# A change to a kernel

A Trainium2 kernel in Tile. Each change is traced through the code before it is run; then its result is given, and at the end why.

## The inputs

From the reference program:

~~~python
D_MODEL = 1024
BATCH = 1
SEQ = 2048
DEPTH = 2
CHUNK = 64
MIX_WIDTH = D_MODEL
ATT_HEADS = 8
ATT_HEAD_DIM = 64
ATT_WIDTH = ATT_HEADS * ATT_HEAD_DIM
LEFT_CHUNKS = 8
BAND = (LEFT_CHUNKS + 1) * CHUNK
REL_CLIP = 256
RET_HEADS = 4
RET_HEAD_DIM = 128
RET_WIDTH = RET_HEADS * RET_HEAD_DIM
SPLIT_WIDTHS = (ATT_WIDTH, ATT_WIDTH, ATT_WIDTH, ATT_WIDTH,
                RET_WIDTH, RET_WIDTH, RET_WIDTH, RET_WIDTH)
IN_WIDTH = sum(SPLIT_WIDTHS)
EPS = 1e-6
ROPE_BASE = 10000.0
NEG_INF = -1e30
kernel_name = "hybrid_chunked_attn_retention"
_drawn_inputs = setup_inputs
def setup_inputs(seed: int = 0) -> dict:
    key = jax.random.key(seed)
    kx, kg, ki, ko, kb, kf = jax.random.split(key, 6)
    x = jax.random.normal(kx, (BATCH, SEQ, D_MODEL), jnp.float32)
    positions = jnp.arange(SEQ, dtype=jnp.int32)
    norm_gain = 1.0 + 0.02 * jax.random.normal(kg, (DEPTH, D_MODEL), jnp.float32)
    w_in = jax.random.normal(ki, (DEPTH, D_MODEL, IN_WIDTH), jnp.float32) * D_MODEL ** -0.5
    w_out = jax.random.normal(ko, (DEPTH, MIX_WIDTH, D_MODEL), jnp.float32) * MIX_WIDTH ** -0.5
    rel_bias = 0.1 * jax.random.normal(kb, (DEPTH, ATT_HEADS, 2 * REL_CLIP + 1), jnp.float32)
    final_gain = 1.0 + 0.02 * jax.random.normal(kf, (D_MODEL,), jnp.float32)
    return {"x": x, "positions": positions, "norm_gain": norm_gain, "w_in": w_in,
            "w_out": w_out, "rel_bias": rel_bias, "final_gain": final_gain}
def setup_inputs(seed=0):
    import zlib
    import numpy as np
    out = dict(_drawn_inputs(seed))
    spreads = {}
    factors = {'rel_bias': 8.0, 'final_gain': 2.703}
    for name, (base, spread) in spreads.items():
        noise = np.random.default_rng([zlib.crc32(name.encode()), seed]).standard_normal(out[name].shape)
        drawn = base * np.exp(spread * noise) if base else spread * noise
        out[name] = __import__('jax').numpy.asarray(drawn.astype(out[name].dtype))
    for name, factor in factors.items():
        out[name] = (out[name] * factor).astype(out[name].dtype)
    return out
~~~

## The kernel

This version passes the check below. Parts that the changes do not touch are left out, as marked.

~~~python
from contextlib import ExitStack
import concourse.bass as bass
import concourse.tile as tile
from concourse import mybir
from concourse.masks import make_identity
from concourse._compat import with_exitstack
F16 = mybir.dt.float16
BF16 = mybir.dt.bfloat16
F32 = mybir.dt.float32
I32 = mybir.dt.int32
AF = mybir.ActivationFunctionType
ALU = mybir.AluOpType
AX = mybir.AxisListType
PSUM = bass.MemoryType.PSUM
DRAM = bass.MemoryType.DRAM
P = 128
EPS = 1e-6
HALF_PI = 1.5707963267948966
RELW = 767
# ... lines 20 to 22 left out
def hybrid_trunk(ctx: ExitStack, tc: tile.TileContext, x, pos, gain, gcol, w_in, w_out, rel, fgain,
                 invf, dmask, dcol, out):
    nc = tc.nc
    SEQ, D = x.shape
    DEPTH = w_in.shape[0]
    KT = D // P
    NT = SEQ // P
    NS = SEQ // 512
    NSW = 4
    act, dve, pool, pe, sp = nc.scalar, nc.vector, nc.gpsimd, nc.tensor, nc.sync
    E = mybir.EngineType
    ctx.enter_context(tc.manual_schedule(engines={E.PE, E.Activation, E.DVE, E.Pool}))
    cp = ctx.enter_context(tc.tile_pool(name="cp", bufs=1))
    b1 = ctx.enter_context(tc.tile_pool(name="b1", bufs=1))
    b2 = ctx.enter_context(tc.tile_pool(name="b2", bufs=2))
    b3 = ctx.enter_context(tc.tile_pool(name="b3", bufs=3))
    hp = ctx.enter_context(tc.tile_pool(name="hp", bufs=NS))
    w4 = ctx.enter_context(tc.tile_pool(name="w4", bufs=4))
    gp = ctx.enter_context(tc.tile_pool(name="gp", bufs=5))
    dp = ctx.enter_context(tc.tile_pool(name="dp", bufs=1, space=DRAM))
    psD = ctx.enter_context(tc.tile_pool(name="psD", bufs=2, space=PSUM))
    psS = ctx.enter_context(tc.tile_pool(name="psS", bufs=1, space=PSUM))
    psR = ctx.enter_context(tc.tile_pool(name="psR", bufs=4, space=PSUM))
# ... lines 46 to 50 left out
    ident = cp.tile([P, P], F32, tag="ident", name="ident")
# ... lines 52 to 54 left out
    invf_sb = cp.tile([P, 1], F32, tag="invf", name="invf_sb")
    gsb = cp.tile([P, DEPTH * KT], F32, tag="gsb", name="gsb")
    dcs = cp.tile([P, 12], F32, tag="dcs", name="dcs")
    y_d = [dp.tile([P, D], F32, tag=f"y_d{t}", name=f"y_d{t}") for t in range(NT)]
    x_d = [dp.tile([P, D], F32, tag=f"x_d{t}", name=f"x_d{t}") for t in range(NT)]
    tab_d = [dp.tile([2, P, 512], F32, tag=f"tab{n}", name=f"tab{n}") for n in range(NS)]
    TWO_PI = 6.283185307179586
    P1 = TWO_PI * 4096.0
    PA, PB, PC, PD = 25600.0, 134.0, 1.921875, 84.0 / 16384.0
    PE_ = P1 - PA - PB - PC - PD
    QA = 6.28125
    QB = round((TWO_PI - QA) * 2.0 ** 21) / 2.0 ** 21
# ... lines 67 to 122 stand in the diff
        e = b2.tile([P, 1], I32, tag="p2e", name=f"e{nm}")
        s = b2.tile([P, 1], I32, tag="p2s", name=f"s{nm}", bufs=8)
        i = b2.tile([P, 1], I32, tag="p2i", name=f"i{nm}", bufs=24)
        dve.tensor_scalar(mx, mx, lo, None, op0=ALU.max)
        dve.tensor_scalar(e, mx.bitcast(I32), 0x7F800000, None, op0=ALU.bitwise_and)
        dve.tensor_scalar(i, e, float(14 << 23), None, op0=ALU.subtract)
        dve.tensor_scalar(s, e, -1.0, float(268 << 23), op0=ALU.mult, op1=ALU.add)
        return s.bitcast(F32), i.bitcast(F32)
    def norm_scale(sq, nm, ig=None, k=14):
        e = b2.tile([P, 1], I32, tag="p2e", name=f"e{nm}")
        s = b2.tile([P, 1], I32, tag="p2s", name=f"s{nm}", bufs=8)
        i = b2.tile([P, 1], I32, tag="p2i", name=f"i{nm}", bufs=24)
        dve.tensor_scalar(e, sq.bitcast(I32), 24, 23, op0=ALU.logical_shift_right, op1=ALU.logical_shift_left)
        dve.tensor_scalar(s, e, -1.0, float((190 + k) << 23), op0=ALU.mult, op1=ALU.add)
        dve.tensor_scalar(i, e, float((64 - k) << 23), None, op0=ALU.add)
        if ig is not None:
            dve.tensor_tensor(i.bitcast(F32), i.bitcast(F32), ig, op=ALU.mult)
        return s.bitcast(F32), i.bitcast(F32)
    gains = {}
    def gain_load(l):
        g = gains[l]
        g.b = cp.tile([P, D], F32, tag="gb", name=f"gb{l}")
        sp.dma_start(g.b, gain[l:l + 1, :].to_broadcast([P, D]))
    def gain_scale(l):
        g = gains[l] = St()
        m = b2.tile([P, KT], F32, tag="gsq", name=f"gsq{l}")
        ss = b2.tile([P, 1], F32, tag="gss", name=f"gss{l}")
        gk = gsb[:, l * KT:(l + 1) * KT]
        dve.tensor_tensor_reduce(out=m, in0=gk, in1=gk, scale=1.0, scalar=0.0, op0=ALU.mult, op1=ALU.add, accum_out=ss)
        ss = lowp(ss, f"g{l}")
        yield
        s_, i_ = norm_scale(allsum(ss, f"g{l}", 2.0 ** -60), f"g{l}", None, -1)
        g.i = b2.tile([P, 1], F32, tag="gi", name=f"gi{l}")
        g.m = b2.tile([P, 1], F32, tag="gm", name=f"gm{l}")
        g.e = b2.tile([P, 1], F32, tag="ge", name=f"ge{l}")
        dve.tensor_copy(g.i, i_)
        dve.scalar_tensor_tensor(out=g.m, in0=g.i, scalar=2.0 ** -20 / D, in1=g.i, op0=ALU.mult, op1=ALU.mult)
        dve.scalar_tensor_tensor(out=g.e, in0=g.i, scalar=2.0 ** -20 * EPS, in1=g.i, op0=ALU.mult, op1=ALU.mult)
        yield
    def mul_cols(tag, a, b, c, nm, bufs=4):
        t_ = b2.tile([P, 1], F32, tag=tag, name=f"{tag}{nm}", bufs=bufs)
        pool.tensor_scalar(t_, a, c, None, op0=ALU.mult)
        if b is not None:
            pool.tensor_tensor(t_, t_, b, op=ALU.mult)
# ... lines 167 to 181 stand in the diff
        if (l, n) not in hT:
# ... lines 183 to 195 stand in the diff
        else:
            act.activation(xt, xt, AF.Copy, scale=rs[:, 0:1])
# ... lines 198 to 207 stand in the diff
        yield
    def split_rows(xt, nm, rows=None):
        if rows is None:
            rows = (b2.tile([P, 1280], F16, tag="sc", name=f"rh{nm}")[:, 0:D],
                    b2.tile([P, 1280], F16, tag="pq", name=f"rl{nm}")[:, 0:D])
        act.activation(rows[0], xt, AF.Copy)
        dve.tensor_tensor(rows[1], xt, rows[0], op=ALU.subtract)
        return rows
# ... lines 216 to 229 stand in the diff
        v = src.rearrange("(k p) c -> p k c", p=P)
        if not halves:
            st = w4.tile([P, KT, P], F32, tag="w4", name=f"st{nm}")
            sp.dma_start(st, v)
            return [(st, 0, KT)]
        h = KT // 2
        st = [b2.tile([P, h, P], F32, tag=("rot2", "rot3")[i], name=f"st{nm}_{i}") for i in range(2)]
# ... lines 237 to 240 left out
    def sumsq(sts, nm, dst):
        m1 = b2.tile([P, len(sts)], F32, tag="m1", name=f"m1{nm}", bufs=4)
        for i, (st, k0, k1) in enumerate(sts):
            act.activation(st if dst is None else dst[:, k0:k1, :], st, AF.Square, accum_out=m1[:, i:i + 1])
        if len(sts) == 2:
            dve.tensor_tensor(m1[:, 0:1], m1[:, 0:1], m1[:, 1:2], op=ALU.add)
        return m1[:, 0:1]
    def lowp(m1, nm):
# ... lines 249 to 256 stand in the diff
        return m2
    def convert(sts, dh, dl, s_):
        for (st, k0, k1) in sts:
            act.activation(dh[:, k0:k1, :], st, AF.Copy, scale=s_[:, 0:1])
        yield
        for (st, k0, k1) in sts:
            dve.scalar_tensor_tensor(out=dl[:, k0:k1, :], in0=st, scalar=s_[:, 0:1], in1=dh[:, k0:k1, :],
                                     op0=ALU.mult, op1=ALU.subtract)
        yield
    class Grp:
        tdone = 0
        vdone = 0
    class Sections:
        def __init__(self, l, s, g, halves=False):
            g.msk = b2.tile([P, P], F32, tag="msk", name=f"msk{l}_{s}")
            sp.dma_start(g.msk, dmask[:, s, :])
            self.l, self.s, self.g, self.halves = l, s, g, halves
            self.nm = f"T{l}_{s}"
            self.sts, self.sq, self.iv, self.sv = [], [None] * 4, [None] * 4, [None] * 4
            g.h = b3.tile([P, 4, KT, P], F16, tag="wh", name=f"wh{self.nm}")
            g.l = b3.tile([P, 4, KT, P], F16, tag="wl", name=f"wl{self.nm}")
# ... lines 278 to 289 stand in the diff
            g.tdone = j + 1
            if j == 1:
                g.c = mul_cols("c", iv[0], iv[1], 2.0 ** 9, nm)
                g.nc = mul_cols("nc", g.c, None, -1.0, nm)
                g.ci = b2.tile([P, 1], F32, tag="ci", name=f"ci{nm}", bufs=4)
                dve.reciprocal(g.ci, g.c)
            if j == 2:
                g.urq = mul_cols("urq", iv[2], None, 2.0 ** -10, nm)
            if j == 3:
                g.urk = mul_cols("urk", iv[3], None, 2.0 ** -10, nm)
    def prep_T(l, s, g, halves=False, w=None):
# ... lines 301 to 303 left out
        for j in range(4):
            if j < 3:
                w.load(j + 1)
            yield
            w.square(j)
            yield
            yield
# ... lines 311 to 317 stand in the diff
        c0 = s * P
        sts = []
        def ld(j):
            o = VSEC[j] * 512 + c0
            sts.append(load_sec(w_in[l, :, o:o + P], f"{nm}{j}"))
        def sq(j):
            return sumsq(sts[j], f"{nm}{j}", g.vh[:, :, j * P:(j + 1) * P])
# ... lines 325 to 346 stand in the diff
            ld(2 + j)
        yield from rest(1)
        m2 = sq(2)
        yield
        yield from rest(1)
        m3 = sq(3)
        dve.tensor_tensor(m2, m2, m3, op=ALU.add)
        m2 = lowp(m2, f"{nm}2")
        yield
# ... lines 356 to 374 stand in the diff
        mm = b2.tile([P, 1], F32, tag="omax", name=f"omax{nm}")
        st = load_sec(w_out[l, :, 0:P], f"{nm}m0")
        for j in range(KT):
            yield
            m1 = sumsq(st, f"{nm}m{j}", None)
            if j + 1 < KT:
                st = load_sec(w_out[l, :, (j + 1) * P:(j + 2) * P], f"{nm}m{j + 1}")
# ... lines 382 to 386 left out
        for _ in range(4):
            yield
        m = allsum(mm, nm)
        sv, iv = norm_scale(m, nm)
# ... lines 391 to 396 left out
        nm = f"O{l}_{c}"
        g.vh = b3.tile([P, KT, 512], F16, tag="wh", name=f"wh{nm}")
        g.vl = b3.tile([P, KT, 512], F16, tag="wl", name=f"wl{nm}")
        sts = [load_sec(w_out[l, :, c * 512:c * 512 + P], f"{nm}0")]
# ... lines 401 to 406 left out
    toep = {}
    NH = 4 * 2 * DEPTH
    rel_d = dp.tile([NH, RELW + 1], F32, tag="rel_d", name="rel_d")
    def rel_reverse():
        c8 = (RELW + 1) // P
        rl = b2.tile([P, D], F32, tag="q", name="rl")
        rt = b1.tile([P, c8, NH], F32, tag="dT", name="rt")
        anti = b1.tile([P, P], F32, tag="ktok", name="anti")
        pool.memset(rl[0:NH, 0:RELW + 1], 0.0)
        pool.memset(anti, 0.0)
        pool.affine_select(out=anti, in_=anti, compare_op=ALU.not_equal, fill=1.0, base=1 - P, pattern=[[1, P]],
                           channel_multiplier=1)
        sp.dma_start(rl[0:NH, 0:RELW], rel)
        yield
        ps = psR.tile([P, c8, NH], F32, tag="small", name="rlt")
        for c in range(c8):
# ... lines 423 to 441 stand in the diff
        yield
    def bias_tiles(l, s, g):
        g.bias = []
        for hh in range(2):
            h = 2 * s + hh
            bt = b3.tile([P, 640], F32, tag="bias", name=f"bias{l}_{h}")
            sp.dma_start(bt, toep[l, h][127:127 + P * (RELW - 1)].rearrange("(p w) -> p w", w=RELW - 1)[:, 0:640])
            pool.memset(bt[64:128, 0:64], NEG)
            pool.memset(bt[0:64, 576:640], NEG)
            pool.tensor_scalar(bt, bt, g.ci[:, 0:1], None, op0=ALU.mult)
            g.bias.append(bt)
            yield
# ... lines 454 to 458 left out
    def later(k, fn):
        deferred.append([k, fn])
# ... lines 461 to 469 left out
    def dense_T(l, s, n, g, st):
        hh, hl = hT[l, n]
        nm = f"{l}_{s}_{n}"
        st.tabc = b1.tile([P, 512], F32, tag="tabc", name=f"tabc{nm}")
        st.tabs = b1.tile([P, 512], F32, tag="tabs", name=f"tabs{nm}")
        def tab_load():
            while n not in tab_done:
                pull(1)
            sp.dma_start(st.tabc, tab_d[n][0])
            sp.dma_start(st.tabs, tab_d[n][1])
        def evacuate(j, ps):
# ... lines 481 to 489 left out
            elif j == 1:
                st.k = b3.tile([P, 2, 512], F16, tag="k", name=f"k{nm}")
                kk = b1.tile([P, 2, 512], F16, tag="swp", name=f"kk{nm}")
# ... lines 493 to 498 left out
                sp.dma_start(st.k[0:64, 1, :], kl[64:128, :])
            else:
                u = g.urq if j == 2 else g.urk
                rot = b2.tile([P, 512], F32, tag=f"rot{j}", name=f"rot{nm}_{j}")
                act.activation(rot, ps, AF.Copy, scale=u[:, 0:1])
                def swap(rot=rot, j=j):
                    swp = b1.tile([P, 512], F32, tag="swp", name=f"swp{nm}_{j}")
# ... lines 506 to 540 stand in the diff
            for kt in range(KT):
# ... lines 542 to 548 stand in the diff
    def dense_V(l, s, n, g, st):
        hh, hl = hT[l, n]
        nm = f"{l}_{s}_{n}"
        st.v = b3.tile([P, 4, 2, 129], F16, tag="v", name=f"v{nm}")
        pool.memset(st.v[:, :, :, 64:65], 1.0)
        st.rv, st.g = [], []
        while g.vdone < 4:
            pull(1)
        for a in range(4):
            ps = psD.tile([P, 512], F32, tag="dense", name=f"dV{nm}_{a}")
# ... lines 559 to 591 left out
            S = psS.tile([P, 1024], F32, tag="S", name=f"S{u.nm}")
# ... lines 593 to 600 left out
            v = b2.tile([P, 640], F32, tag="sc", name=f"sc{u.nm}")[:, 0:w]
# ... lines 602 to 606 left out
            pq = b2.tile([P, 1280], F16, tag="pq", name=f"pq{u.nm}")
# ... lines 608 to 614 left out
            o = psR.tile([P, 512], F32, tag="small", name=f"o{u.nm}")
# ... lines 616 to 621 left out
                rl = b2.tile([P, 1], F32, tag="rl", name=f"rl{u.nm}")
# ... lines 623 to 651 left out
            r1 = psR.tile([P, 512], F32, tag="small", name=f"r1{nm}")
            pe.matmul(r1[:, 0:P], st.rk[:, cs], st.rq[:, cs], start=True, stop=True)
            dT = b1.tile([P, P], F32, tag="dT", name=f"dT{nm}")
# ... lines 655 to 660 left out
            r2 = psR.tile([P, 512], F32, tag="small", name=f"r2{nm}")
# ... lines 662 to 678 left out
                y = b1.tile([P, P], F32, tag="yr", name=f"yr{nm}")
# ... lines 680 to 686 left out
        u.nm = f"y{l}_{t}"
        u.t = t
        u.y = w4.tile([P, D], F32, tag="w4", name=f"yy{u.nm}")
# ... lines 690 to 692 left out
        u.x = w4.tile([P, D], F32, tag="w4", name=f"xx{u.nm}")
        sp.dma_start(u.x, x[u.t * P:(u.t + 1) * P, :] if l == 0 else x_d[u.t])
    def y_scale(l, u, go):
# ... lines 696 to 704 left out
        act.activation(u.y, u.y, AF.Copy, scale=sy[:, 0:1])
        u.sc = b2.tile([P, 1], F32, tag="osc", name=f"osc{u.nm}", bufs=4)
        dve.tensor_tensor(u.sc, iy, go.oi, op=ALU.mult)
    def y_split(u):
        u.rows = split_rows(u.y, u.nm)
    def y_turn(u):
        u.h = b1.tile([P, KT, P], F16, tag=("qq", "tabc")[u.t % 2], name=f"yh{u.nm}")
        u.lo = b1.tile([P, KT, P], F16, tag=("swp", "tabs")[u.t % 2], name=f"yl{u.nm}")
        transpose_rows(u.rows, u.h, u.lo)
    def final(t, xt):
        junk = psS.tile([P, D], F32, tag="S", name=f"fj{t}")
        rs = rms(xt, 1.0 / D, EPS, f"f{t}", junk)
        yield
        yield
        keep(dve.scalar_tensor_tensor(out=xt, in0=xt, scalar=rs[:, 0:1], in1=ring["fg"], op0=ALU.mult, op1=ALU.mult))
        sp.dma_start(out[t * P:(t + 1) * P, :], xt)
        yield
        yield
# ... lines 723 to 729 stand in the diff
            ring["fss"] = ss
# ... lines 731 to 737 stand in the diff
        act.activation(lo, lo, AF.Copy, scale=rs[:, 0:1])
        sp.dma_start(out[t * P:(t + 1) * P, :], xt)
    def wout_first(l, go, us):
        us.append(y_load(l, 0))
        x_load(l, us[0])
        us.append(y_load(l, 1))
        for _ in range(3):
            yield
        y_scale(l, us[0], go)
        for _ in range(4):
# ... lines 748 to 753 left out
    def wout(l, go, gc, us, wT=None):
        pnorm = pturn = None
        for t in range(NT):
            u = us[t]
            for i in range(6):
# ... lines 759 to 775 left out
                if i % 3 == 0:
                    ps = psD.tile([P, 512], F32, tag="dense", name=f"dO{l}_{t}_{c}")
                for m in range(8 * (i % 3), 8 * (i % 3) + 8):
                    kt, w = divmod(m, 3)
                    h_, w_ = ((u.h, gc[c].vh), (u.h, gc[c].vl), (u.lo, gc[c].vh))[w]
                    pe.matmul(ps, h_[:, kt, :], w_[:, kt, :], start=(m == 0), stop=(m == 23))
                if i % 3 == 2:
                    xs = u.x[:, c * 512:(c + 1) * 512]
                    keep(dve.scalar_tensor_tensor(out=xs, in0=ps, scalar=u.sc[:, 0:1], in1=xs, op0=ALU.mult, op1=ALU.add))
                    if l + 1 == DEPTH and t + 1 == NT:
                        final_half(t, u.x, c)
                if i < 5:
                    yield
# ... lines 789 to 795 stand in the diff
            yield
        if pturn is not None:
            next(pturn, None)
        if pnorm is not None:
            push(pnorm, 5)
        yield
    bg = []
    tab_done = set()
    def push(gen, steps):
        bg.append([gen, steps])
    def pull(k):
        for _ in range(k):
# ... lines 808 to 815 left out
        for _ in gen:
# ... lines 817 to 822 left out
    def run(gen, att, thirds):
        left = thirds
        for _ in gen:
            tick()
            if att[0] is not None and next(att[0], att) is att:
                att[0] = None
            ring["att_done"] = att[0] is None
            todo = sum(max(b[1], 0) for b in bg)
            if todo == 0 and bg:
                todo = 1
# ... lines 833 to 841 stand in the diff
            yield
            if t - 2 in nx:
                next(nx[t - 2])
                next(nx[t - 2])
            if t - 3 in nx:
                next(nx[t - 3])
            yield
# ... lines 849 to 855 stand in the diff
    def weave(*gens):
        gens = list(gens)
        while gens:
            for g_ in list(gens):
                try:
                    next(g_)
                except StopIteration:
                    gens.remove(g_)
                    continue
                yield
    xa = b3.tile([P, 2, D], F32, tag="wh", name="xa")
    xb = b3.tile([P, 2, D], F32, tag="wl", name="xb")
    xs0 = [xa[:, 0, :], xa[:, 1, :], xb[:, 0, :], xb[:, 1, :]]
    states = {}
    st0 = states[0, 0, 0] = St()
    g00 = grp(0, 0)
    W = Sections(0, 0, g00)
    def x_in(t):
        sp.dma_start(xs0[t], x[t * P:(t + 1) * P, :])
# ... lines 875 to 927 stand in the diff
        go = Grp()
        for s in range(NSW):
            g = grp(l, s)
            for n in range(NS):
                first = (l, s, n) == (0, 0, 0)
                if not first:
                    st = St()
# ... lines 935 to 958 stand in the diff
                        push(prep_O(l, 0, gO[0], go), 9)
                if n == NS - 1 and s == 1 and l + 1 < DEPTH:
# ... lines 961 to 972 stand in the diff
                if n == NS - 1:
                    if s + 1 < NSW:
                        push(prep_V(l, s + 1, grp(l, s + 1)), 23)
                    else:
                        push(prep_O(l, 1, gO[1], go), 9)
                run(dense_V(l, s, n, g, st), att, 24 if n == NS - 1 and s < NSW - 1 else 12)
                if att[0] is not None:
                    drain(att[0])
                att = [attention(l, s, n, g, st, states.get((l, s, n - 1)))]
# ... lines 982 to 987 left out
        run((next(wo) for _ in range(30)), att, 30)
        if l + 1 < DEPTH:
            push(prep_T(l + 1, 0, grp(l + 1, 0), True, wT), 21)
        run((next(wo) for _ in range(6 * NT - 30 - 6)), att, 6 * NT - 30 - 6)
        pull(1000)
        if l + 1 < DEPTH:
            pV = prep_V(l + 1, 0, grp(l + 1, 0))
# ... lines 995 to 1003 left out
    invf = np.concatenate([inv, inv]).astype(np.float32)[:, None]
    g = 1.0 - 2.0 ** (-5.0 - np.arange(4, dtype=np.float64))
    sc = 128.0 ** -0.5
# ... lines 1007 to 1009 left out
    dcol = np.zeros((128, 12))
# ... lines 1011 to 1032 left out
def kernel(**inputs):
# ... lines 1034 to 1040 left out
    for name, a in arrays_of(inputs).items():
        arrays[f"in_{name}_dram"] = a
        args.append(nc.dram_tensor(f"in_{name}_dram", a.shape, _mybir.dt.from_np(a.dtype), kind="ExternalInput").ap())
    shape = arrays["in_x_dram"].shape
    args.append(nc.dram_tensor("out_0_dram", shape, _mybir.dt.from_np(_np.dtype("float32")), kind="ExternalOutput").ap())
# ... lines 1046 to 1049 left out
~~~

## The check

Each version is built for the chip and then run in the instruction-level simulator with its race detector on. The run must end, and the outputs must be finite and agree with the reference within bounds. A version can fail by a data race, a semaphore race, a deadlock, NaN or inf, wrong values, a read of memory that it has not written, or a refusal by the build. The simulator fills memory that was never written with NaN and refuses most reads of bytes that still belong to an earlier tile. Tile gives a tile its slot at its first write; tiles of one tag take their slots in the order in which the code first writes them, while other ready work may be reordered; a deadlock over slots is found when the kernel is built.

## Change 1, to the kernel above

~~~diff
--- before.py
+++ after.py
@@ -67,56 +67,59 @@
     QC = TWO_PI - QA - QB
     MAGIC = 12582912.0
     PI_CL = 3.14159250259399414
-    def tables(ns, wks):
-        for n, wk in zip(ns, wks):
-            ang, k, r, k2 = (wk[:, i, :] for i in range(4))
+    def tables(n, wk, on, pi=None):
+        ang, k, r, k2 = (wk[:, i, :] for i in range(4))
+        if pi is None:
             pi = k2.bitcast(I32)
-            for hf in range(2):
-                o = n * 512 + hf * 256
-                sp.dma_start(pi[hf * 64:(hf + 1) * 64, :], pos[None, o:o + 256].to_broadcast([64, 256]))
-            def mulsub(dst, kk, c):
-                dve.scalar_tensor_tensor(out=dst, in0=kk, scalar=-c, in1=dst, op0=ALU.mult, op1=ALU.add)
-            def rnd(dst, src, mul):
-                dve.tensor_scalar(dst, src, mul, MAGIC, op0=ALU.mult, op1=ALU.add)
-                dve.tensor_scalar(dst, dst, -MAGIC, None, op0=ALU.add)
-            dve.tensor_copy(ang, pi)
-            dve.tensor_scalar(ang, ang, invf_sb[:, 0:1], None, op0=ALU.mult)
-            rnd(k, ang, 1.0 / P1)
-            for c in (PA, PB, PC):
-                mulsub(ang, k, c)
-            yield
-            dve.tensor_scalar(k2, k, -(PD + PE_), None, op0=ALU.mult)
-            dve.tensor_tensor(k2, k2, ang, op=ALU.add)
-            rnd(k2, k2, 1.0 / TWO_PI)
-            mulsub(ang, k2, QA)
-            mulsub(ang, k, PD)
-            yield
-            mulsub(ang, k2, QB)
-            mulsub(ang, k, PE_)
-            mulsub(ang, k2, QC)
-            yield
-            dve.tensor_scalar(ang, ang, PI_CL, -PI_CL, op0=ALU.min, op1=ALU.max)
-            dve.tensor_scalar(k, ang, HALF_PI, -TWO_PI, op0=ALU.is_gt, op1=ALU.mult)
-            dve.tensor_tensor(k, k, ang, op=ALU.add)
-            dve.tensor_scalar(k, k, HALF_PI, PI_CL, op0=ALU.add, op1=ALU.min)
-            yield
-        for wk in wks:
-            ang, k, r, k2 = (wk[:, i, :] for i in range(4))
-            act.activation(r, ang, AF.Sin)
-            act.activation(k2, k, AF.Sin)
-            dve.tensor_scalar(ang, r, -1.0, None, op0=ALU.mult)
-        yield
-        for n, wk in zip(ns, wks):
-            ang, k, r, k2 = (wk[:, i, :] for i in range(4))
-            for hf in range(2):
-                sl = slice(hf * 64, hf * 64 + 64)
-                cs = slice(hf * 256, hf * 256 + 256)
-                sp.dma_start(tab_d[n][0, 0:64, cs], k2[sl, :])
-                sp.dma_start(tab_d[n][0, 64:128, cs], k2[sl, :])
-                sp.dma_start(tab_d[n][1, 0:64, cs], ang[sl, :])
-                sp.dma_start(tab_d[n][1, 64:128, cs], r[sl, :])
-            tab_done.add(n)
-            yield
+        for hf in range(2):
+            o = n * 512 + hf * 256
+            sp.dma_start(pi[hf * 64:(hf + 1) * 64, :], pos[None, o:o + 256].to_broadcast([64, 256]))
+        yield
+        def mulsub(dst, kk, c):
+            if on is dve:
+                on.scalar_tensor_tensor(out=dst, in0=kk, scalar=-c, in1=dst, op0=ALU.mult, op1=ALU.add)
+            else:
+                on.tensor_scalar(r, kk, -c, None, op0=ALU.mult)
+                on.tensor_tensor(dst, dst, r, op=ALU.add)
+        def rnd(dst, src, mul):
+            on.tensor_scalar(dst, src, mul, MAGIC, op0=ALU.mult, op1=ALU.add)
+            on.tensor_scalar(dst, dst, -MAGIC, None, op0=ALU.add)
+        on.tensor_copy(ang, pi)
+        on.tensor_scalar(ang, ang, invf_sb[:, 0:1], None, op0=ALU.mult)
+        yield
+        rnd(k, ang, 1.0 / P1)
+        yield
+        for c in (PA, PB, PC):
+            mulsub(ang, k, c)
+            yield
+        on.tensor_scalar(k2, k, -(PD + PE_), None, op0=ALU.mult)
+        on.tensor_tensor(k2, k2, ang, op=ALU.add)
+        yield
+        rnd(k2, k2, 1.0 / TWO_PI)
+        yield
+        for kk, c in ((k2, QA), (k, PD), (k2, QB), (k, PE_), (k2, QC)):
+            mulsub(ang, kk, c)
+            yield
+        on.tensor_scalar(ang, ang, PI_CL, -PI_CL, op0=ALU.min, op1=ALU.max)
+        on.tensor_scalar(k, ang, HALF_PI, -TWO_PI, op0=ALU.is_gt, op1=ALU.mult)
+        yield
+        on.tensor_tensor(k, k, ang, op=ALU.add)
+        on.tensor_scalar(k, k, HALF_PI, PI_CL, op0=ALU.add, op1=ALU.min)
+        yield
+        act.activation(r, ang, AF.Sin)
+        act.activation(k2, k, AF.Sin)
+        on.tensor_scalar(ang, r, -1.0, None, op0=ALU.mult)
+        yield
+        for hf in range(2):
+            sl = slice(hf * 64, hf * 64 + 64)
+            cs = slice(hf * 256, hf * 256 + 256)
+            sp.dma_start(tab_d[n][0, 0:64, cs], k2[sl, :])
+            sp.dma_start(tab_d[n][0, 64:128, cs], k2[sl, :])
+            sp.dma_start(tab_d[n][1, 0:64, cs], ang[sl, :])
+            sp.dma_start(tab_d[n][1, 64:128, cs], r[sl, :])
+        tab_done.add(n)
+        yield
+    TAB_STEPS = 18
     class St:
         pass
     def pow2_scale(mx, lo, nm):
@@ -167,15 +170,13 @@
         return t_
     hT = {}
     ring = {}
-    def rms(xt, m, e, nm, junk, on_dve=False):
-        ss = b2.tile([P, 1], F32, tag="ss", name=f"ss{nm}")
-        if on_dve:
-            dve.tensor_tensor_reduce(out=junk, in0=xt, in1=xt, scale=1.0, scalar=0.0, op0=ALU.mult, op1=ALU.add,
-                                     accum_out=ss)
-        else:
-            act.activation(junk, xt, AF.Square, accum_out=ss)
+    def rms(xt, m, e, nm, junk):
+        ss = b2.tile([P, 1], F32, tag="ss", name=f"ss{nm}", bufs=4)
+        act.activation(junk, xt, AF.Square, accum_out=ss)
+        return rms_of(ss, m, e, nm)
+    def rms_of(ss, m, e, nm):
         dve.tensor_scalar(ss, ss, m, e, op0=ALU.mult, op1=ALU.add)
-        rs = b2.tile([P, 1], F32, tag="rs", name=f"rs{nm}")
+        rs = b2.tile([P, 1], F32, tag="rs", name=f"rs{nm}", bufs=4)
         pool.tensor_tensor(rs, ss, mhalf, op=ALU.pow)
         return rs
     def hT_of(l, n):
@@ -183,13 +184,12 @@
             hT[l, n] = (hp.tile([P, KT, 512], F16, tag="hTh", name=f"hTh{l}_{n}"),
                         hp.tile([P, KT, 512], F16, tag="hTl", name=f"hTl{l}_{n}"))
         return hT[l, n]
-    def norm(l, t, xt, sq_dve=False, mul_dve=False, by_pe=False, rows=None):
+    def norm(l, t, xt, mul_dve=False, rows=None):
         n, a = divmod(t, 4)
         hT_of(l, n)
         hh, hl = (h_[:, :, a * P:(a + 1) * P] for h_ in hT[l, n])
         nm = f"n{l}_{t}"
-        rs = rms(xt if sq_dve else xt.rearrange("p (k c) -> p k c", c=P), gains[l].m, gains[l].e, nm,
-                 psS.tile([P, D], F32, tag="S", name=f"pj{nm}") if sq_dve else hh, sq_dve)
+        rs = rms(xt.rearrange("p (k c) -> p k c", c=P), gains[l].m, gains[l].e, nm, hh)
         yield
         if mul_dve:
             dve.scalar_tensor_tensor(out=xt, in0=xt, scalar=rs[:, 0:1], in1=gains[l].b, op0=ALU.mult, op1=ALU.mult)
@@ -198,10 +198,6 @@
             yield
             pool.tensor_tensor(xt, xt, gains[l].b, op=ALU.mult)
         yield
-        if by_pe:
-            transpose_split(xt, hh, hl, nm)
-            yield
-            return
         rw = split_rows(xt, nm, rows)
         yield
         transpose_rows(rw, hh, hl)
@@ -216,14 +212,43 @@
     def transpose_rows(rows, dh, dl):
         sp.dma_start_transpose(out=dh, in_=rows[0])
         sp.dma_start_transpose(out=dl, in_=rows[1])
-    def transpose_split(src, dh, dl, nm):
-        for h in range(2):
-            k0, k1 = h * KT // 2, (h + 1) * KT // 2
-            pt = psR.tile([P, KT // 2, P], F32, tag="small", name=f"pt{nm}_{h}")
-            for kt in range(k0, k1):
-                pe.transpose(pt[:, kt - k0, :], src[:, kt * P:(kt + 1) * P], ident)
-            act.activation(dh[:, k0:k1, :], pt, AF.Copy)
-            dve.tensor_tensor(dl[:, k0:k1, :], pt, dh[:, k0:k1, :], op=ALU.subtract)
+    class Tok:
+        def __init__(self, t, xt, rows):
+            self.t, self.x, self.rows, self.nm = t, xt, rows, f"n0_{t}"
+            self.hh, self.hl = (h_[:, :, t % 4 * P:(t % 4 + 1) * P] for h_ in hT_of(0, t // 4))
+        def sq(self):
+            self.ss = b2.tile([P, 1], F32, tag="ss", name=f"ss{self.nm}", bufs=4)
+            act.activation(self.hh, self.x.rearrange("p (k c) -> p k c", c=P), AF.Square, accum_out=self.ss)
+        def rs(self):
+            self.r = rms_of(self.ss, gains[0].m, gains[0].e, self.nm)
+        def mul(self):
+            dve.scalar_tensor_tensor(out=self.x, in0=self.x, scalar=self.r[:, 0:1], in1=gains[0].b, op0=ALU.mult,
+                                     op1=ALU.mult)
+        def tr(self):
+            self.pt = []
+            for h in range(2):
+                pt = psR.tile([P, KT // 2, P], F32, tag="small", name=f"pt{self.nm}_{h}")
+                for kt in range(KT // 2):
+                    c = (h * KT // 2 + kt) * P
+                    pe.transpose(pt[:, kt, :], self.x[:, c:c + P], ident)
+                self.pt.append(pt)
+        def hi(self):
+            if self.rows:
+                self.rw = (b2.tile([P, 1280], F16, tag="sc", name=f"rh{self.nm}")[:, 0:D],
+                           b2.tile([P, 1280], F16, tag="pq", name=f"rl{self.nm}")[:, 0:D])
+                act.activation(self.rw[0], self.x, AF.Copy)
+                return
+            for h in range(2):
+                act.activation(self.hh[:, h * KT // 2:(h + 1) * KT // 2, :], self.pt[h], AF.Copy)
+        def lo(self):
+            if self.rows:
+                dve.tensor_tensor(self.rw[1], self.x, self.rw[0], op=ALU.subtract)
+                return
+            for h in range(2):
+                ks = slice(h * KT // 2, (h + 1) * KT // 2)
+                dve.tensor_tensor(self.hl[:, ks, :], self.pt[h], self.hh[:, ks, :], op=ALU.subtract)
+        def dma(self):
+            transpose_rows(self.rw, self.hh, self.hl)
     TSEC = (0, 1, 4, 5)
     VSEC = (2, 6, 3, 7)
     def load_sec(src, nm, halves=False):
@@ -249,8 +274,9 @@
         mb = b2.tile([P, 1], BF16, tag="mb", name=f"mb{nm}", bufs=4)
         dve.tensor_copy(mb, m1)
         return mb
-    def allsum(mb, nm, lo=2.0 ** -60):
-        ps = psR.tile([P, 512], F32, tag="small", name=f"ms{nm}")
+    def allsum(mb, nm, lo=2.0 ** -60, ps=None):
+        if ps is None:
+            ps = psR.tile([P, 512], F32, tag="small", name=f"ms{nm}")
         pe.matmul(ps[:, 0:1], ones.to_broadcast([P, P]), mb, start=True, stop=True)
         m2 = b2.tile([P, 1], F32, tag="m2", name=f"m2{nm}")
         dve.tensor_scalar(m2, ps[:, 0:1], lo, None, op0=ALU.max)
@@ -278,12 +304,15 @@
         def load(self, j):
             o = TSEC[j] * 512 + self.s * P
             self.sts.append(load_sec(w_in[self.l, :, o:o + P], f"{self.nm}{j}", self.halves))
-        def square(self, j):
+        def square(self, j, part=None):
             nm = f"{self.nm}{j}"
-            self.sq[j] = lowp(sumsq(self.sts[j], nm, self.g.h[:, j]), nm)
-        def scale(self, j):
+            if part != 1:
+                self.sq[j] = sumsq(self.sts[j], nm, self.g.h[:, j])
+            if part != 0:
+                self.sq[j] = lowp(self.sq[j], nm)
+        def scale(self, j, ps=None):
             nm = f"{self.nm}{j}"
-            self.sv[j], self.iv[j] = norm_scale(allsum(self.sq[j], nm), nm, gains[self.l].i)
+            self.sv[j], self.iv[j] = norm_scale(allsum(self.sq[j], nm, ps=ps), nm, gains[self.l].i)
         def split(self, j):
             g, iv, nm = self.g, self.iv, self.nm
             yield from convert(self.sts[j], g.h[:, j], g.l[:, j], self.sv[j])
@@ -311,7 +340,18 @@
             yield
             w.scale(j)
             yield from w.split(j)
-    def prep_V(l, s, g, quick=False):
+    def V_units(l, s, g, iv, nm):
+        g.urv = mul_cols("urv", iv[1], None, 2.0 ** -10, nm)
+        g.ugh = mul_cols("ugh", iv[2], None, 2.0 ** -11, nm)
+        g.ka = mul_cols("ka", iv[0], iv[2], 2.0 ** -5, nm)
+        gk = mul_cols("gqk", iv[2], dcs[:, 4 + s:5 + s], 2.0 ** -11, nm)
+        yield
+        dve.tensor_tensor(gk, gk, gk, op=ALU.mult)
+        dve.reciprocal(gk, gk)
+        g.ra = mul_cols("ra", gk, dcs[:, 8 + s:9 + s], 1.0, nm)
+        g.re = mul_cols("re", gk, None, EPS, nm)
+        yield
+    def prep_V(l, s, g):
         nm = f"V{l}_{s}"
         g.vh = b3.tile([P, KT, 512], F16, tag="wh", name=f"wh{nm}")
         g.vl = b3.tile([P, KT, 512], F16, tag="wl", name=f"wl{nm}")
@@ -325,22 +365,17 @@
         def cv(j, s_):
             return convert(sts[j], g.vh[:, :, j * P:(j + 1) * P], g.vl[:, :, j * P:(j + 1) * P], s_)
         def rest(k):
-            for _ in range(0 if quick else k):
+            for _ in range(k):
                 yield
         ld(0)
         ld(1)
         yield
         iv = [None] * 3
         m1 = [None] * 2
-        if quick:
-            for j in range(2):
-                m1[j] = lowp(sq(j), f"{nm}{j}")
-                yield
         for j in range(2):
-            if not quick:
-                yield
-                m1[j] = lowp(sq(j), f"{nm}{j}")
-                yield from rest(3)
+            yield
+            m1[j] = lowp(sq(j), f"{nm}{j}")
+            yield from rest(3)
             m = allsum(m1[j], f"{nm}{j}")
             sv, iv[j] = norm_scale(m, f"{nm}{j}", gains[l].i)
             yield from cv(j, sv)
@@ -356,19 +391,10 @@
         yield from rest(2)
         m = allsum(m2, f"{nm}2")
         sv, iv[2] = norm_scale(m, f"{nm}2", gains[l].i)
-        cvs = [cv(2, sv), cv(3, sv)]
-        for c in cvs if quick else ():
-            next(c)
-        g.urv = mul_cols("urv", iv[1], None, 2.0 ** -10, nm)
-        g.ugh = mul_cols("ugh", iv[2], None, 2.0 ** -11, nm)
-        g.ka = mul_cols("ka", iv[0], iv[2], 2.0 ** -5, nm)
-        gk = mul_cols("gqk", iv[2], dcs[:, 4 + s:5 + s], 2.0 ** -11, nm)
-        dve.tensor_tensor(gk, gk, gk, op=ALU.mult)
-        dve.reciprocal(gk, gk)
-        g.ra = mul_cols("ra", gk, dcs[:, 8 + s:9 + s], 1.0, nm)
-        g.re = mul_cols("re", gk, None, EPS, nm)
-        for c in cvs:
-            yield from c
+        for _ in V_units(l, s, g, iv, nm):
+            pass
+        yield from cv(2, sv)
+        yield from cv(3, sv)
         g.vdone = 4
     def prep_Omax(l, go):
         nm = f"O{l}"
@@ -423,19 +449,18 @@
             pe.transpose(ps[:, c, :], rl[0:NH, c * P:(c + 1) * P], ident[0:NH, 0:NH])
         dve.tensor_copy(rt, ps)
         yield
-        pr = psS.tile([P, 8, P], F32, tag="S", name="rlr")
-        for c in range(c8):
-            pe.matmul(pr[0:NH, c8 - 1 - c, :], rt[:, c, :], anti, start=True, stop=True)
-        dve.tensor_copy(rl[0:NH, 0:RELW + 1], pr[0:NH, 0:c8, :].rearrange("p c i -> p (c i)"))
+        for hf in range(2):
+            pr = psR.tile([P, c8 // 2, P], F32, tag="small", name=f"rlr{hf}")
+            for c in range(c8 // 2):
+                pe.matmul(pr[0:NH, c, :], rt[:, c8 - 1 - hf * c8 // 2 - c, :], anti, start=True, stop=True)
+            dve.tensor_copy(rl[0:NH, hf * P * c8 // 2:(hf + 1) * P * c8 // 2],
+                            pr[0:NH].rearrange("p c i -> p (c i)"))
         sp.dma_start(rel_d, rl[0:NH, 0:RELW + 1])
         yield
-    def gains_rest():
-        for l in range(1, DEPTH):
-            yield from gain_scale(l)
     def bias_scratch(l, s):
         for hh in range(2):
             h = 2 * s + hh
-            d = dp.tile([P * RELW], F32, tag=f"toep{l}_{h}", name=f"toep{l}_{h}")
+            d = dp.tile([P * RELW], F32, tag=f"toep{h % 4}", name=f"toep{l}_{h}")
             sp.dma_start(d.rearrange("(p w) -> p w", w=RELW),
                          rel_d[l * 8 + h:l * 8 + h + 1, 1:RELW + 1].to_broadcast([P, RELW]))
             toep[l, h] = d
@@ -506,35 +531,40 @@
                     sp.dma_start(swp[0:64, :], rot[64:128, :])
                     sp.dma_start(swp[64:128, :], rot[0:64, :])
                     def turn():
-                        if j == 2 and first:
-                            tab_load()
                         pool.tensor_tensor(rot, rot, st.tabc, op=ALU.mult)
                         pool.tensor_tensor(swp, swp, st.tabs, op=ALU.mult)
                         pool.tensor_tensor(rot, rot, swp, op=ALU.add)
-                    later(11 if j == 2 and first else 3, turn)
+                    later(8 if j == 2 and new else 3, turn)
                 if j == 2:
                     st.rq = rot
                     swap()
+                    if new:
+                        later(5, tab_load)
                 else:
                     st.rk = rot
-                    later(9 if first else 2, swap)
-        first = (l, s, n) == (0, 0, 0)
+                    later(9 if first else 6 if new else 2, swap)
+        new = (l, s) == (0, 0)
+        first = new and n == 0
         if first:
             ps = [psD.tile([P, 512], F32, tag="dense", name=f"dT{nm}_{j}") for j in range(2)]
-            for (j, a) in ((0, 0), (0, 1), (1, 0), (1, 1), (0, 2), (1, 2), (0, 3), (1, 3)):
+            for (j, a) in ((0, 0), (0, 1), (0, 2), (1, 0), (1, 1), (1, 2), (0, 3), (1, 3)):
                 cs = slice(a * P, (a + 1) * P)
                 m = 0
                 for (w_, h_) in ((g.h, hh), (g.h, hl), (g.l, hh)):
                     for kt in range(KT):
                         pe.matmul(ps[j][:, cs], w_[:, j, kt, :], h_[:, kt, cs], start=(m == 0), stop=(m == 23))
                         m += 1
-                if a == 3:
-                    evacuate(j, ps[j])
+                yield
+            for j in range(2):
+                evacuate(j, ps[j])
                 yield
         for j in range(2 if first else 0, 4):
-            if j == 2 and not first:
+            if j == 2 and not new:
                 tab_load()
-            ps = psD.tile([P, 512], F32, tag="dense", name=f"dT{nm}_{j}")
+            if first:
+                ps = psR.tile([P, 512], F32, tag="small", name=f"dT{nm}_{j}")
+            else:
+                ps = psD.tile([P, 512], F32, tag="dense", name=f"dT{nm}_{j}")
             while g.tdone <= j:
                 pull(1)
             m = 0
@@ -542,7 +572,7 @@
                 for (w_, h_) in ((g.h, hh), (g.h, hl), (g.l, hh)):
                     pe.matmul(ps, w_[:, j, kt, :], h_[:, kt, :], start=(m == 0), stop=(m == 23))
                     m += 1
-                    if m in (8, 16):
+                    if m in (8, 16) or (m == 24 and first):
                         yield
             evacuate(j, ps)
             yield
@@ -723,7 +753,7 @@
     def final_half(t, xt, c):
         lo, hi = xt[:, 0:512], xt[:, 512:1024]
         junk = psS.tile([P, D], F32, tag="S", name=f"fj{t}_{c}")
-        ss = b2.tile([P, 1], F32, tag="ss", name=f"ssf{t}_{c}")
+        ss = b2.tile([P, 1], F32, tag="ss", name=f"ssf{t}_{c}", bufs=4)
         act.activation(junk[:, 0:512], (lo, hi)[c], AF.Square, accum_out=ss)
         if c == 0:
             dve.tensor_scalar(ss, ss, 1.0 / D, EPS, op0=ALU.mult, op1=ALU.add)
@@ -731,7 +761,7 @@
             pool.tensor_tensor(lo, lo, ring["fg"][:, 0:512], op=ALU.mult)
             return
         dve.scalar_tensor_tensor(out=ss, in0=ss, scalar=1.0 / D, in1=ring["fss"], op0=ALU.mult, op1=ALU.add)
-        rs = b2.tile([P, 1], F32, tag="rs", name=f"rsf{t}")
+        rs = b2.tile([P, 1], F32, tag="rs", name=f"rsf{t}", bufs=4)
         pool.tensor_tensor(rs, ss, mhalf, op=ALU.pow)
         dve.scalar_tensor_tensor(out=hi, in0=hi, scalar=rs[:, 0:1], in1=ring["fg"][:, 512:1024], op0=ALU.mult,
                                  op1=ALU.mult)
@@ -789,7 +819,7 @@
             if l + 1 < DEPTH:
                 sp.dma_start(x_d[t], u.x)
                 pturn = pnorm
-                pnorm = norm(l + 1, t, u.x, False, t >= NT - 1, False,
+                pnorm = norm(l + 1, t, u.x, t >= NT - 1,
                              [w_[:, 2 + t % 2].rearrange("p k c -> p (k c)") for w_ in (wT.g.h, wT.g.l)] if t < 4 else None)
             else:
                 pnorm = final(t, u.x) if t + 1 < NT else None
@@ -833,9 +863,8 @@
             if bg:
                 pull(min(-(-todo // max(left, 1)), todo))
             left -= 1
-    def norms_from_input(ts, xt=None):
-        ld, nx = xt is None, {}
-        xt = {} if ld else xt
+    def norms_from_input(ts):
+        nx, xt = {}, {}
         for t in range(ts[0], ts[-1] + 4):
             if t - 3 in nx:
                 next(nx[t - 3])
@@ -849,7 +878,7 @@
             if t - 1 in xt:
                 nx[t - 1] = norm(0, t - 1, xt[t - 1])
                 next(nx[t - 1])
-            if ld and t in ts:
+            if t in ts:
                 xt[t] = w4.tile([P, D], F32, tag="w4", name=f"xin{t}")
                 sp.dma_start(xt[t], x[t * P:(t + 1) * P, :])
             yield
@@ -875,53 +904,99 @@
     def go_on(*gens):
         for g_ in gens:
             next(g_, None)
+    far = [hT_of(0, n) for n in (0, NS - 1, NS - 2)][1:]
+    late = [h_.rearrange("p k c -> p (k c)").bitcast(F32)[:, i * D:(i + 1) * D] for f in far for h_ in f for i in range(2)]
+    vst = [[(late[4 + j].rearrange("p (k c) -> p k c", c=P), 0, KT)] for j in range(4)]
+    vs_ = {}
+    row = b2.tile([P, D], F32, tag="q", name="row")
+    one = b1.tile([P, P], F32, tag="yr", name="one")
+    pi0 = b2.tile([P, 256], I32, tag="rot3", name="pi0")
+    pool.memset(one, 1.0)
     x_in(0)
     sp.dma_start(gsb, gcol)
+    sp.dma_start(row[0:1, :], gain[0:1, :])
     W.load(0)
+    for t in range(1, 4):
+        x_in(t)
+    W.load(1)
+    sp.dma_start(invf_sb, invf)
+    rl_ = rel_reverse()
+    go_on(rl_)
+    t0 = tables(0, xs0[0].rearrange("p (k c) -> p k c", c=256), pool, pi0)
+    go_on(t0)
+    W.load(2)
+    W.load(3)
+    sp.dma_start(dcs, dcol)
+    for j in range(4):
+        o = VSEC[j] * 512
+        sp.dma_start(vst[j][0][0], w_in[0, :, o:o + P].rearrange("(k p) c -> p k c", p=P))
+    for t in range(4, 8):
+        sp.dma_start(late[t - 4], x[t * P:(t + 1) * P, :])
     gs = gain_scale(0)
     go_on(gs, gs)
-    gain_load(0)
-    x_in(1)
-    W.load(1)
-    x_in(2)
-    x_in(3)
-    W.load(2)
-    W.load(3)
-    sp.dma_start(invf_sb, invf)
-    sp.dma_start(dcs, dcol)
-    nx = [norm(0, t, xs0[t], t == 2, True, True) for t in range(4)]
+    gains[0].b = cp.tile([P, D], F32, tag="gb", name="gb0")
+    xk = [Tok(t, xs0[t] if t < 4 else late[t - 4], t >= 4) for t in range(8)]
     hv = [W.split(j) for j in range(4)]
-    pV = prep_V(0, 0, g00, True)
-    rl_ = rel_reverse()
-    go_on(nx[0])
-    W.square(0)
-    go_on(nx[1])
-    W.scale(0)
-    go_on(nx[0], hv[0])
-    W.square(1)
-    go_on(hv[0], nx[0], hv[0], nx[1], nx[2])
     d0 = dense_T(0, 0, 0, g00, st0)
-    go_on(d0)
-    W.scale(1)
-    go_on(hv[1], nx[1], hv[1], hv[1], nx[3], nx[2], pV)
-    far = hT_of(0, NS - 1)
-    x4 = {}
-    for i in range(4 if NS > 2 else 0):
-        x4[4 + i] = far[i // 2].rearrange("p k c -> p (k c)").bitcast(F32)[:, (i % 2) * D:(i % 2 + 1) * D]
-        sp.dma_start(x4[4 + i], x[(4 + i) * P:(5 + i) * P, :])
-    go_on(rl_, d0, d0, nx[2])
-    W.square(2)
-    go_on(nx[3], d0, d0)
-    W.scale(2)
-    go_on(nx[3], d0, hv[2], d0, hv[2], hv[2])
-    W.square(3)
-    go_on(d0, pV)
-    W.scale(3)
-    go_on(hv[3], hv[3], hv[3], pV)
-    t0 = tables([0], [xs0[0].rearrange("p (k c) -> p k c", c=256)])
-    push(pV, 10)
-    push(rl_, 2)
-    push(bias_scratch(0, 0), 1)
+    g00.vh = b3.tile([P, KT, 512], F16, tag="wh", name="whV0_0")
+    g00.vl = b3.tile([P, KT, 512], F16, tag="wl", name="wlV0_0")
+    m1, iv, sv = [None] * 4, [None] * 3, [None] * 3
+    bs0, bt0 = bias_scratch(0, 0), bias_tiles(0, 0, g00)
+    ps_ = {}
+    def V_sq(j):
+        m1[j] = sumsq(vst[j], f"V0_0{j}", g00.vh[:, :, j * P:(j + 1) * P])
+    def V_lp(j):
+        if j == 2:
+            dve.tensor_tensor(m1[2], m1[2], m1[3], op=ALU.add)
+        m1[j] = lowp(m1[j], f"V0_0{j}")
+    def V_sc(j):
+        sv[j], iv[j] = norm_scale(allsum(m1[j], f"V0_0{j}", ps=ps_["ms"][:, 8 + j:9 + j]), f"V0_0{j}", gains[0].i)
+    def V_cv(j):
+        if j not in vs_:
+            vs_[j] = convert(vst[j], g00.vh[:, :, j * P:(j + 1) * P], g00.vl[:, :, j * P:(j + 1) * P], sv[min(j, 2)])
+        next(vs_[j])
+    vu = []
+    def V_un():
+        if not vu:
+            vu.append(V_units(0, 0, g00, iv, "V0_0"))
+        next(vu[0])
+    def gain_rows():
+        ps = psS.tile([P, D], F32, tag="S", name="gbp")
+        for h in range(2):
+            pe.matmul(ps[:, h * 512:(h + 1) * 512], one[0:1, :], row[0:1, h * 512:(h + 1) * 512], start=True, stop=True)
+        act.activation(gains[0].b, ps, AF.Copy)
+        ps_["ms"] = psS.tile([P, D], F32, tag="S", name="ms0")
+    steps = {"d": lambda: go_on(d0), "t": lambda: go_on(t0), "r": lambda: go_on(rl_), "gb": gain_rows,
+             "vu": V_un, "bs": lambda: go_on(bs0), "bt": lambda: go_on(bt0)}
+    for t in range(8):
+        for f in ("sq", "rs", "mul", "tr", "hi", "lo", "dma"):
+            steps[f"x{f}{t}"] = getattr(xk[t], f)
+    for j in range(4):
+        steps[f"Wsq{j}"] = lambda j=j: W.square(j, 0)
+        steps[f"Wlp{j}"] = lambda j=j: W.square(j, 1)
+        steps[f"Wsc{j}"] = lambda j=j: W.scale(j, ps_["ms"][:, 4 + j:5 + j])
+        steps[f"Wcv{j}"] = lambda j=j: go_on(hv[j])
+        steps[f"Vsq{j}"] = lambda j=j: V_sq(j)
+        steps[f"Vlp{j}"] = lambda j=j: V_lp(j)
+        steps[f"Vsc{j}"] = lambda j=j: V_sc(j)
+        steps[f"Vcv{j}"] = lambda j=j: V_cv(j)
+    def do(names):
+        for nm in names.split():
+            steps[nm]()
+    do("xsq0 xrs0 gb xmul0 Wsq0 xtr0 Wlp0 xsq1 Wsc0 xhi0 t xlo0 Wcv0 xrs1 xsq2 Wcv0 t xsq3 xmul1 d Wsq1 xrs2 xtr1 xrs3 xhi1 "
+       "Wlp1 t xmul2 Wsc1 Wsq2 xtr2 xhi2 t Wlp2 xlo1 Wsc2 Wcv1 r t xlo2 Wcv2 d Wsq3 xmul3 r t d Vsq0 Wlp3 Wcv1 Wcv1 Wsc3 xtr3 "
+       "xhi3 d t Vlp0 Wcv3 xlo3 Vsc0 Vsq1 d t Vcv0 Vlp1 Wcv2 Wcv2 d Vsq2 Vsc1 t d Wcv3 Wcv3 Vcv1 d t Vcv0 d r Vsq3 d t Vcv1 d "
+       "Vlp2 xsq4 d bs t xsq5 xrs4 Vsc2 vu d Vcv2 t d xmul4 xrs5 xsq6 d t Vcv3 Vcv2 vu xhi4 d xmul5 t Vcv3 xsq7 xrs6 d t d "
+       "xlo4 xhi5 xmul6 t")
+    g00.vdone = 4
+    def rounds(lists):
+        for names in lists:
+            do(names)
+            yield
+    t1 = tables(1, xs0[1].rearrange("p (k c) -> p k c", c=256), dve)
+    steps["u"] = lambda: go_on(t1)
+    push(rounds(["xdma4 xlo5 xhi6 t", "xdma5 xlo6 xrs7 xmul7 t", "xdma6 xhi7 xlo7 t u", "xdma7 t u", "u u bt", "u u", "u u",
+                 "u u", "u u", "u u bt", "u u", "u u"]), 12)
     att = [None]
     for l in range(DEPTH):
         gO = [Grp(), Grp()]
@@ -935,24 +1010,24 @@
                     states[l, s, n] = st
                     dT = dense_T(l, s, n, g, st)
                 else:
-                    st, dT = st0, d0
+                    st = st0
                 if n == 0 and not first:
                     bs, bt = bias_scratch(l, s), bias_tiles(l, s, g)
                     later(1, lambda bs=bs: next(bs))
                     later(5, lambda bt=bt: next(bt))
                     later(21, lambda bt=bt: next(bt))
-                if (l, s) == (0, 0):
-                    tabs = [tables([i], [xs0[i].rearrange("p (k c) -> p k c", c=256)]) for i in range(1, NS)]
-                    if n == 1:
-                        push(tabs[0], 6)
-                    if 0 < n and n + 1 < NS:
-                        push(norms_from_input(range(4 * n + 4, 4 * n + 8)), 21)
-                    if n == 1:
-                        push(tabs[1], 6)
-                    if n == 2:
-                        push(tabs[2], 6)
-                        push(gains_rest(), 2)
-                if n == min(2 if (l, s) == (0, 0) else 1, NS - 1):
+                if (l, s) == (0, 0) and n > 0:
+                    tab = [tables(n, xs0[n].rearrange("p (k c) -> p k c", c=256), dve)] if n > 1 else [t1]
+                    if n + 1 < NS:
+                        push(weave(*tab, norms_from_input(range(4 * n + 4, 4 * n + 8))), 21 + TAB_STEPS)
+                    else:
+                        push(tab[0], TAB_STEPS)
+                if (l, s, n) == (0, 1, 1):
+                    for l_ in range(1, DEPTH):
+                        gr = gain_scale(l_)
+                        later(2, lambda gr=gr: next(gr))
+                        later(10, lambda gr=gr: next(gr))
+                if n == (2 if (l, s) == (0, 0) else 1):
                     if s + 1 < NSW:
                         push(prep_T(l, s + 1, grp(l, s + 1)), 25)
                     else:
@@ -961,12 +1036,8 @@
                     gain_load(l + 1)
                 if n == min(2, NS - 1) and s == 1:
                     push(prep_Omax(l, go), 13)
-                run(dT, att, 6 if first else 10 if n == 0 else 20 if (l, s) == (0, 0) else 24)
-                if first:
-                    bt = bias_tiles(0, 0, g00)
-                    later(7, lambda bt=bt: next(bt))
-                    later(9, lambda bt=bt: next(bt))
-                    push(weave(norms_from_input(range(4, 8), x4 or None), t0), 27)
+                if not first:
+                    run(dT, att, 10 if n == 0 else 24)
                 if n == NS - 1 and s == NSW - 1:
                     us = []
                     push(wout_first(l, go, us), 10)
~~~

### Trace

1. Hunks in order.
   - `tables`: one generator per n, on a chosen engine, with optional `pi`; 17 yields (`TAB_STEPS = 18`).
   - `rms`/`rms_of`: `ss`, `rs` get bufs=4.
   - `norm`: loses `sq_dve` and `by_pe`.
   - `transpose_split` becomes class `Tok` (tags ss, small, sc, pq).
   - `allsum`, `square`, `scale`: optional `ps`, split parts.
   - `V_units` is taken out of `prep_V`; `quick` goes.
   - `rel_reverse`: `pr` moves from S to two "small" tiles.
   - `bias_scratch`: tag `toep{h % 4}`.
   - `dense_T`: new order, 18 yields for the first, j=2,3 in psR.
   - `final_half`: bufs=4. `norms_from_input`: `xt` argument dropped.
   - Prologue: `late`, `vst`, `row` (q), `one` (yr), `pi0` (rot3), the `do` list, `rounds`.
   - Main loop: pushes of `tables` move; `gains_rest` becomes `later` calls.

2. Is each `d` step fed? Steps 1 to 8 follow (0,0),(0,1),(0,2),(1,0),(1,1),(1,2),(0,3),(1,3). Before d1 stand `xhi0 xlo0 Wcv0 Wcv0`; before d2 `xhi1 xlo1`; before d3 `xhi2 xlo2`; before d4 two more `Wcv1` (three in all, so `g.l[:,1]` and `g.c` exist); before d5 `xhi3 xlo3`. d9 and d10 evacuate. d11 needs `tdone` above 2: `Wcv2 Wcv2` before d6 gives 3, `Wcv3 Wcv3` before d8 gives 4. The list holds 18 `d`, and 8+2+4+4 = 18. No pull on an empty `bg`. `Wcv0` runs only twice, so `tdone = 1` is never set, but hv[1] sets 2 and the branches cover only j = 1, 2, 3.

3. `t`: one prologue call plus 17 in the list exhausts 17 yields, so table 0 is stored. Pool uses `r` as scratch in `mulsub`, and `r` has no live value until the Sin. Pool operands are SBUF, as its lack of PSUM access demands. `ang` is first written after `xtr0` has read xs0[0]. `u`: 1+1+2*8 = 18 calls, so t1 ends inside the 12 rounds.

4. `late`: far holds hT n=3 then n=2; each [8,512] F16 tile is 8 KiB, two 4 KiB views each, eight views. x4..x7 sit in n=3, the V weights in n=2. `norms_from_input(range(8, 12))` writes n=2 at n=1, after the last `Vcv3`; n=3 is written at n=2, after `xdma7` in round 4. The order is kept by tile tracking.

5. PSUM: `gbp` is read by `act.activation(gains[0].b, ps, AF.Copy)` before `ms0` takes S. Every `allsum` in `ms0` is a single start/stop matmul in its own column, so the `has_written` clear of the bank, as the Trainium skill's PSUM page describes it, destroys no open sum. "small" order: gain sum, pt0 x2, pt1 x2, pt2 x2, rlt, rlr x2, pt3 x2, dT2, dT3. At `xtr2` pt1 still holds two slots while pt0 has been released by `xlo0`. At rlt, `xlo1` precedes on DVE. At rlr, `xlo2` precedes. Four slots suffice.

6. `toep{h % 4}`: s=0 uses 0,1; s=1 uses 2,3; s=2 reuses 0,1, after both `bt` steps of s=0 in the rounds. The highest element read, 127+128*766 = 98175, is below the 98176 limit. Closed.

7. sc/pq, two slots: rh4, rh5, then rh6 in round 1 after `xdma4` in the same round; rh7 in round 3 after `xdma5` in round 2. Closed by that order.

8. Who holds "wl", bufs=3? First writes: `xb` (x_in(2), x_in(3)), W's `g.l`, `g00.vl`. The fourth "wl" tile is `g.l` of `Sections(0, 1, ...)`, made by `prep_T(0, 1)`. "wh" has xa, W's `g.h`, `g00.vh`. Which accesses of xa and xb remain once the prologue is done? xs0[0] belongs to t0 and xs0[1] to t1, both finished, so xa can go. xs0[2] and xs0[3] are views of xb, and they serve `tables(2, ...)` and `tables(3, ...)`.

9. When are these pushed? The new text: `tab = [tables(n, xs0[n]..., dve)] if n > 1 else [t1]`, so `tables(2)` is pushed at n=2 and `tables(3)` only at n=3, by `push(tab[0], TAB_STEPS)`. `push(prep_T(l, s + 1, grp(l, s + 1)), 25)` still stands at n == 2 for (0,0). The removed text pushed tabs[1] at n=1 and tabs[2] at n=2, the latter ahead of the prep_T push in the same trip. That ordering is gone.

10. Does prep_T reach a write of `g.l` before tables(3) is traced? At n=2 `bg` has 39 + 25 = 64 steps. `run(dT, att, 24)` has 12 yields: ceil(64/24) = 3 per tick, 36 taken, 28 left. `run(dense_V, att, 12)` takes 3 per tick and, with its expected 12 yields, clears the 28. So prep_T's splits, whose `convert` does `dve.scalar_tensor_tensor(out=dl...)` into `g.l`, are traced in trip n=2. The body of `pull` is left out; were some of prep_T left over, it would still stand ahead of tables(3) in the list if that is served from the front.

11. Could another "wl" slot free first? W's `g.l` is a matmul operand of `dense_T(0, 0, 3)`, and `g00.vl` serves dense_V(0, 0, 3). Both come in trip n=3, traced later than the DVE write, and PE's fixed order puts them behind earlier dense and attention work that needs DVE. `manual_schedule` covers `E.DVE`, so these cannot be moved ahead of the split write. The split write waits for a slot; the slot waits for tables(3); tables(3) is behind the split write on the DVE queue. That is a closed cycle.

12. Could `g.h` suffer too? Its slot comes from xa, free after t1. Only "wl" is stuck.

13. Remaining places: `one`, `row`, `pi0` are each consumed in the prologue, `one` and `pi0` before the next tile of their tags is needed, `row` before the third tile of tag q (bufs=2). `gain_scale(1)` at (0,1,1) precedes its use in layer 1. No second fault found.

14. Ranking: the slot cycle on "wl" does not depend on timing and is met when slots are assigned in the build. The prologue traces clean. The one reservation is the unseen body of `pull`. The expected outcome is a deadlock over slots: prep_T(0,1)'s `g.l` against xb, which tables(3) still needs.

Verdict before the run: it deadlocks (chance of passing: 8 in 100).

### Result

The version deadlocked.

~~~text
DeadlockException: Deadlock detected!
Tile msk0_2_3868 (needed by I-3869, InstDMACopy from kernel.py::298) is waiting for a slot of tag 'msk' of pool 'b2' (bufs=2); all of that tag's slots are held by msk0_0_143, msk0_1_2034.
Tile bias0_3_3747 (needed by I-3748, InstDMACopy from kernel.py::473) is waiting for a slot of tag 'bias' of pool 'b3' (bufs=3); all of that tag's slots are held by bias0_0_887, bias0_1_967, bias0_2_3275.
Tile stV0_10_2806 (needed by I-2807, InstDMACopy from kernel.py::258) is waiting for a slot of tag 'w4' of pool 'w4' (bufs=4); all of that tag's slots are held by stT0_10_2038, stT0_11_2064, stT0_12_2142, stT0_13_2251.
Tile wlT0_1_2037 (needed by I-2097, InstTensorScalarPtr from kernel.py::289) is waiting for a slot of tag 'wl' of pool 'b3' (bufs=3); all of that tag's slots are held by wlT0_0_146, wlV0_0_217, xb_142.
If the tiles on a line above must be live at the same time, raise bufs= for their tag or give some of them another tag.
  line 1117, in kernel: with _tile.TileContext(nc) as tc:
~~~

## Trying a fix

Steps 9 to 11 found this fault. wlT0_1_2037 waits at I-2097, a DVE write in prep_T, for wlT0_0_146, wlV0_0_217 or xb_142; tables(3) is pushed behind it. The repair can trace that last use of xb first, as the removed push did. The other waits follow.

~~~diff
--- before.py
+++ after.py
@@ -1021,6 +1021,6 @@
                     if n + 1 < NS:
                         push(weave(*tab, norms_from_input(range(4 * n + 4, 4 * n + 8))), 21 + TAB_STEPS)
-                    else:
-                        push(tab[0], TAB_STEPS)
+                    if n + 2 == NS:
+                        push(tables(NS - 1, xs0[NS - 1].rearrange("p (k c) -> p k c", c=256), dve), TAB_STEPS)
                 if (l, s, n) == (0, 1, 1):
                     for l_ in range(1, DEPTH):
~~~

Trip n=2 now queues the weave of 39 steps, tables(3) with 18 and prep_T with 25, so both remaining users of xb precede the write of wlT0_1 on DVE and its slot can come free. The 82 steps still fit at about four per tick, and tab_done holds 3 before dense_T needs it. The generator built at n=3 is never run. Left-out lines of pull and a fault hidden by this build error are the risk. Chance of passing: 80 in 100.

The patched version passed the check.

The pass confirms the cause: with tables(3) queued ahead of prep_T in trip n=2, the build finds no deadlock, and no second fault shows. It cures the fault for the check and was not run on a chip. Given up is only the later trip for the fourth table: its 18 steps join n=2. Pushing prep_T at n=3, behind tables(3), is another place. The generator built at n=3 is dead code.

## Why change 1 failed

The rule comes from the code and the message: on an engine in fixed order, a new tile's first write must not stand ahead of work that every holder of its tag's slots still needs before it can be released. In the passing kernel `push(tabs[2], 6)` preceded the prep_T push at n = 2, which kept the last use of `xb` ahead of the write to `g.l`.

On a chip. The build stops while the instructions are being ordered, so no program exists and nothing reaches a chip.

The trace in hindsight. The forecast was right, by the right cause: steps 8 to 11 name the slot holders that the message prints, and step 9 decides.

Step 6, "The highest element read, 127+128*766 = 98175": that is the slice's exclusive end. The highest element read is 127+127*766+639 = 98048, so the bound still holds.

Step 10, "takes 3 per tick": from 28 with 12 left, the first ticks take 3 and the later ones take 2. The 28 are still cleared, and 36 and 28 recount correctly.

Step 10 rested on the left-out body of `pull`, and step 11 on the partly left-out `evacuate` and `dense_V`. The message settles both doubts: `xb` is still held while the write waits, and so are the other two. Step 11 puts the last access of `xb` by tables(3) on `dve`. The last accesses are the `sp.dma_start` stores into `tab_d`, but they need the DVE work before them, so the cycle stands. No `wh` line appears, as step 12 expected. The pass of the patched version agrees with step 13, which found no second fault.

To carry over. When background work is moved between loop trips under a manual schedule, list the holders of each tag's slots at every new tile's first write. Check that enough of them for the new tile can be released without any work that stands behind that write: their last uses may be on another engine, but what those uses wait for must not be queued behind it.
